# Two-layer modulated hybrid attention with product-key expert lookup over three tiles

A Trainium2 kernel in raw Bass, and a series of changes to it. Each change is traced through the code, then its result is given.

The kernel runs two layers over one prompt tile and two sample tiles of 128 tokens. Each layer does a modulated norm, projections, twelve attention heads, an output projection and sixteen half scores per tile group for the expert search. Expert work is cut into twelve units of 64 pairs: DVE picks experts and forms dot products, Pool prepares the row indices for the gathers, PE adds the weighted rows in `ps_acc`, and ACT copies and evaluates functions. `segments()` pairs one unit's dot products with another unit's row sums, while the dense program of a tile group is stepped alongside, item by item, on PE, ACT and DVE. All order between engines comes from counted semaphores; the PSUM tensors `ps_mm`, `ps_tr`, `ps_mb` and `ps_acc` are shared by many stages.

## The inputs

The reference program's inputs, by name, type and shape:

~~~text
x_prompt: float32 [1, 128, 1024]
x_sample: float32 [1, 256, 1024]
cache_a_k: float32 [1, 2, 128, 2, 64]
cache_a_v: float32 [1, 2, 128, 2, 64]
cache_b_k: float32 [1, 2, 128, 6, 2, 32]
cache_b_v: float32 [1, 2, 128, 6, 64]
c: float32 [1, 1024]
c_ctx: float32 [1024]
ada_w: float32 [2, 1024, 6144]
ada_b: float32 [2, 6144]
norm1_g: float32 [2, 1024]
norm2_g: float32 [2, 1024]
w_in: float32 [2, 1024, 2560]
qn_a: float32 [2, 64]
kn_a: float32 [2, 64]
qn_b: float32 [2, 32]
kn_b: float32 [2, 32]
lam_q1: float32 [2, 32]
lam_k1: float32 [2, 32]
lam_q2: float32 [2, 32]
lam_k2: float32 [2, 32]
subln_g: float32 [2, 64]
out_norm_a: float32 [2, 384]
out_norm_c: float32 [2, 256]
conv_w: float32 [2, 3, 256]
conv_b: float32 [2, 256]
w_out: float32 [2, 1024, 1024]
peer_wq: float32 [2, 1024, 2048]
peer_keys: float32 [2, 8, 2, 128, 128]
peer_u: float32 [2, 16384, 1024]
peer_v: float32 [2, 16384, 1024]
~~~

## The kernel

This version passes the check below. Parts that the changes do not touch are left out, as marked.

~~~python
from contextlib import ExitStack
import numpy as np
import concourse.bass as bass
from concourse import mybir
F32 = mybir.dt.float32
U32 = mybir.dt.uint32
ALU = mybir.AluOpType
ACT = mybir.ActivationFunctionType
AXX = mybir.AxisListType.X
P = 128
DM = 1024
KC = DM // P
DEPTH = 2
T = 3
COND = (1, 0, 0)
P_TILES, S_TILES = (0,), (1, 2)
EPS = 1e-6
HD, DK = 64, 32
A_HEADS, A_KV, B_HEADS, CW = 6, 2, 6, 256
AW, BW = A_HEADS * HD, B_HEADS * HD
QA, KA, VA = 0, AW, AW + A_KV * HD
QB = VA + A_KV * HD
KB, VB = QB + BW, QB + 2 * BW
CI = VB + BW
CB, CC = CI + CW, CI + 2 * CW
DPROJ = CC + CW
GA, GB = (VA - QA) // HD, (VB - QB) // DK
N_KEYS = 128
P_HEADS, TOPK = 8, 16
N_EXPERTS = N_KEYS * N_KEYS
NH = T * P_HEADS
GRID_W, ROPE_BASE = 64, 10000.0
PAST = 128
NB = 512
ADA_CHUNKS = 6 * DM // NB
IN_CHUNKS = DPROJ // NB
OUT_CHUNKS = DM // NB
Q_CHUNKS = P_HEADS * 2 * P // NB
WRING = 2
RING_HOMES = 3
HOMES = WRING + RING_HOMES
HOME_ROWS = KC * NB // DM
UNIT_HEADS = P_HEADS // 2
UNIT = UNIT_HEADS * TOPK
UNITS_ALL = DEPTH * T * 2
RING = 14
LEAD = 14
LAG = 12
QUADS = 4
QROWS = P // QUADS
PER = P // UNIT
PARTS = 4
PART = UNIT // PARTS
SPREAD = PART * QROWS + QROWS
GATE_AT = UNIT - 12
EARLY_ROWS = (1, 5, 7, 11)
ROWS_AT = UNIT - 8
ROWS_HEAD = 2
ROWS_PQ = 9
AHEAD = 2
ROWS = 12
UNITS = A_HEADS + 2 * B_HEADS
HEADS = A_HEADS + B_HEADS
QK_PARTS = 4
QK_CHUNKS = 3
QK_BESIDE = QK_PARTS // (IN_CHUNKS - QK_CHUNKS)
WEIGHTS = {False: dict(norm=9, proj=8, late_proj=4, qk=2.5, keys_t=1.5, tile=6, head=4.2, last=2, out=10, pq=7),
           True: dict(norm=10, proj=9, late_proj=9, qk=3, keys_t=3, tile=8, head=7, last=2, out=9, pq=5)}
def steps(tiles):
    nt = len(tiles)
# ... lines 71 to 76 left out
FIRST_PQ = 2 * AHEAD + 1
def split_at(tiles):
    return len(steps(tiles)) - 16 + FIRST_PQ
def after_out(tiles):
    return steps(tiles).index("out") + OUT_CHUNKS * len(tiles)
SPARSE = 2 * QUADS
EARLY, LATE = (0, UNIT // 2), (UNIT // 2, UNIT)
GELU_A = 0.044715
GELU_B = float(np.sqrt(2.0 / np.pi))
NEG = -3.0e38
PARAMS = {}
# ... lines 88 to 93 left out
N_PARAMS = _at
C_ZERO, C_ID, C_IOTA, C_EPS, C_PLUS = 0, P, 3 * P, 3 * P + TOPK, 3 * P + TOPK + 1
C_PICK = C_PLUS + 3
N_CONST = C_PICK + ROWS
COND_AT, COND_COLS = 5, 5 + QROWS
ROPE_W = 2 * HD + 2 * DK
N_DENSE = 2 * ROPE_W
# ... lines 101 to 128 left out
    def item(self):
        self.due += self.share
        while self.at < len(self.steps) and self.done < self.due - 1e-6:
            self.step()
    def end(self):
        while self.at < len(self.steps):
            self.step()
class Segment:
    def __init__(self, u, v, beside=None, last=False, rows=(0, UNIT)):
        self.u, self.v, self.beside, self.last = u, v, beside, last
        self.first_row, self.end_row = rows
# ... lines 140 to 144 left out
    def rows_added(self, i):
        if self.v is None:
            return None
        if self.u is not None and self.first_row:
            return self.first_row + i // SPARSE * QUADS if i % SPARSE == SPARSE - 1 else None
        return self.first_row + i - self.lag - QUADS + 1 if i % QUADS == QUADS - 1 and i >= self.lag else None
P0, S0, P1, S1 = (0, P_TILES), (0, S_TILES), (1, P_TILES), (1, S_TILES)
def pieces(name):
    if name is None:
        return (), 1
    if name == "start":
        return (Piece(P0, 0, split_at(P_TILES)),), 1
    if name == "s0_first":
        return (Piece(P0, split_at(P_TILES), None, 2.5), Piece(S0, 0, S0_HALF)), UNIT
    if name == "s0_last":
        return (Piece(S0, S0_HALF, after_out(S_TILES)),), UNIT
    if name == "s0_end":
        return (Piece(S0, after_out(S_TILES), split_at(S_TILES)),), UNIT // 2
    if name == "s0_rest":
        return (Piece(S0, split_at(S_TILES)),), REST_ITEMS
    if name == "p1":
        return (Piece(P1),), 3 * UNIT + 20
    if name == "s1_first":
        return (Piece(S1, 0, S1_HALF),), UNIT
    if name == "s1_last":
        return (Piece(S1, S1_HALF, after_out(S_TILES)),), UNIT
    if name == "s1_end":
        return (Piece(S1, after_out(S_TILES), split_at(S_TILES)),), UNIT // 2
    return (Piece(S1, split_at(S_TILES)),), REST_ITEMS
def segments():
    order = (Segment(0, None, "s0_first", True), Segment(1, 0, "s0_last", True),
             Segment(None, 1, "s0_end", True, EARLY), Segment(2, 1, "s0_rest", True, LATE),
            Segment(3, 2, "p1"), Segment(4, 3, "p1"), Segment(5, 4, "p1"), Segment(None, 5, "p1", True),
            Segment(6, None, "s1_first", True), Segment(7, 6, "s1_last", True),
             Segment(None, 7, "s1_end", True, EARLY), Segment(8, 7, "s1_rest", True, LATE),
            Segment(9, 8), Segment(10, 9), Segment(11, 10), Segment(None, 11))
    for g, after in zip(order, order[1:]):
        g.next_u = after.u
    return order
REST_ITEMS = 40
S0_HALF = 23
S1_HALF = 20
def ada(l, first, last):
    return [("ada", l, n) for n in range(first, last)]
def modulation_plan():
    rest = ada(0, 4, ADA_CHUNKS) + ada(1, 0, ADA_CHUNKS)
    kinds = steps(P_TILES)
    heads = kinds.index("head")
    places = [kinds.index("keys_t") - 1] * 2 + list(range(heads, heads + 10)) + [kinds.index("last")]
    prompt, sample = {}, {}
    for at, which in zip(places, rest):
        prompt.setdefault(at, []).append(which)
        if which == ("ada", 0, 9):
            prompt[at].append(("gain", 1))
    keys_t = steps(S_TILES).index("keys_t")
    places = [keys_t - 3] + [keys_t - 2] * 2 + [keys_t - 1] * 2 + [keys_t, keys_t + 1]
    for at, which in zip(places, rest[13:], strict=True):
        sample.setdefault(at, []).append(which)
    sample[places[-1]].append(("gain", 2))
    return {P0: prompt, S0: sample}
FIRST = ada(0, 0, 4) + [("gain", 0)]
PLAN = modulation_plan()
# ... lines 207 to 221 left out
CHUNKS = chunks()
CHUNK = {which: c for c, which in enumerate(CHUNKS)}
FIRST_OUT, FIRST_Q = CHUNK["out", 0, P_TILES, 0], CHUNK["q", 0, P_TILES, 0]
# ... lines 225 to 233 left out
HOME, LATEST = homes()
ADA_ORDER = {which: n for n, which in enumerate(c for c in CHUNKS if c[0] == "ada")}
SAMPLES = [l * T + t for l in range(DEPTH) for t in S_TILES]
HOLD_BEFORE = {2 * tau: tau for tau in SAMPLES}
# ... lines 238 to 257 left out
LOOKUPS = lookups()
PLACE = {which: n for n, which in enumerate(LOOKUPS)}
# ... lines 260 to 269 left out
def pair_of(i):
    return UNIT // QUADS * (i % QUADS) + i // QUADS
def build(nc, x_prompt, x_sample, cache_a_k, cache_a_v, cache_b_k, cache_b_v, cond, ada_w, ada_b, norm_g,
          w_in, params, w_out, peer_wq, peer_keys, peer_u, peer_v, const, dense_const,
          y_prompt, y_sample, new_a_k, new_a_v, new_b_k, new_b_v):
    with ExitStack() as ctx:
        def sb(name, shape, dt=F32):
            return ctx.enter_context(nc.sbuf_tensor(name, shape, dt))
        def psum(name):
            return ctx.enter_context(nc.psum_tensor(name, [P, 2 * NB], F32))
        def sem(name):
            return ctx.enter_context(nc.semaphore(name))
# ... lines 282 to 377 left out
        def mm(i, n=NB):
            return ps_mm[:, (i % 2) * NB:(i % 2) * NB + n]
        def tr(i, n=NB):
            return ps_tr[:, (i % 2) * NB:(i % 2) * NB + n]
        def tight(l, tiles):
            return l > 0 and tiles == P_TILES
        def transposed(l, tiles):
            return ps_mm if tight(l, tiles) else ps_tr
        def keys_at(l, tiles, j):
            return ps_mb[:, NB:2 * NB] if tight(l, tiles) else tr(j)
        def scores_at(l, tiles, g, n):
            return mm(0, n) if tight(l, tiles) else mm(g, n)
        def probs_at(l, tiles, head, n):
            return mm(1, n) if tight(l, tiles) else tr(head, n)
        def key_scores_at(l, tiles, i, n):
            return tr(i, n) if (l, tiles) == P0 else ps_mb[:, (i % 2) * NB:(i % 2) * NB + n]
        def rows_at(unit):
            if unit not in EARLY_ROWS:
                return ps_acc[:, P:2 * P]
            return ps_mm[:, 0:P] if unit == UNITS_ALL - 1 else ps_mb[:, NB:NB + P]
        def early_row(l, tiles):
            unit = l * 2 * T + 1
            return unit if tiles == S_TILES and unit in EARLY_ROWS else None
        def conv_up(l, tiles):
            return ps_mb[:, CW:2 * CW] if tight(l, tiles) else ps_mb[:, NB:NB + CW]
        def buffers(l, tiles):
            return 1 if tight(l, tiles) else 2
        const_loaded = sem("const_loaded")
        x_loaded = sem("x_loaded")
# ... lines 407 to 488 left out
        def probs_slot(head, second=0):
            return 3 + head % 2 if second else head % 3
        def units(head):
            return (head,) if head < A_HEADS else (2 * head - A_HEADS, 2 * head - A_HEADS + 1)
        def nth(l, tiles, per, i):
            return (l * T + tiles[0]) * per + i + 1
        def group_nth(l, tiles, i=0, per=1):
            return (l * 2 + (tiles == S_TILES)) * per + i + 1
        def held(tau):
            return tau // T * len(S_TILES) + tau % T
        def slot_nth(l, tiles, i):
            return l * 4 + (tiles == S_TILES) + i + 1
        def slot(table, n):
            return PLACE[table, n] % RING
        def landed(table, n):
            return (PLACE[table, n] // RING + 1) * 16
# ... lines 505 to 519 left out
        def filled(c):
            return w_full[HOME[c][0]], HOME[c][1] * 16
        @block.sync
        def _(sp):
# ... lines 524 to 542 left out
            def columns(w, n):
                return w.rearrange("(k p) n -> p k n", p=P)[:, :, n * NB:(n + 1) * NB]
# ... lines 545 to 558 left out
            def layer_constants(l):
                if l:
                    sp.wait_ge(ps_done, group_nth(l - 1, S_TILES, 15, 16))
                sp.dma_start(par[:], params[l:l + 1, :].partition_broadcast(P).rearrange("p o n -> p (o n)")).then_inc(params_loaded, 16)
                sp.dma_start(dense[:], dense_const).then_inc(params_loaded, 16)
# ... lines 564 to 587 left out
        def _(pool):
            pool.memset(mods[:].rearrange("p l d -> p (l d)"), 0.0).then_inc(mods_zero, 1)
            def base(tau):
                return float(tau // T * N_EXPERTS)
# ... lines 592 to 598 left out
            def take_unit(unit):
                pool.wait_ge(rows_ready, unit + 1)
                pool.sem_inc(gather_may, 1)
                pool.tensor_scalar(v_rows[:, unit % 2, :], turned_rows[:], base(unit // 2), None, ALU.add).then_inc(rows_taken, 1)
# ... lines 603 to 631 left out
        def _(pe):
            pe.wait_ge(const_loaded, 3 * 16)
            pe.wait_ge(cond_ready, 1)
            def arrived(*which):
                c = CHUNK[which]
                pe.wait_ge(*filled(c))
                return home(c)
# ... lines 639 to 665 left out
            def shift(d):
                return consts[:, C_ID - d:C_ID - d + P]
            def norm(l, tiles, stage):
                for j, t in enumerate(tiles):
                    i = stage * len(tiles) + j
                    broadcast(ps_mb[:], l, t, (GAIN1, GAIN2)[stage]).then_inc(gain_bc, 1)
                    broadcast(ps_mm[:], l, t, (SHIFT1, SHIFT2)[stage]).then_inc(shift_bc, 1)
                    pe.wait_ge(h_ready, nth(l, tiles, 2, i))
                    if j:
                        pe.wait_ge(hT_ready, nth(l, tiles, 2, i - 1))
                    src = merged[:] if stage == 0 else h2[:, t, :]
                    for k in range(KC):
                        last = pe.transpose(transposed(l, tiles)[:, k * P:(k + 1) * P], src[:, k * P:(k + 1) * P], ident)
                    last.then_inc(h_mm, 1)
                    yield "norm"
            def dense_stages(l, tiles):
                w_, nt = work_of[tiles], len(tiles)
                nk = w_.slots
                if l or tiles == S_TILES:
                    pe.wait_ge(ps_ready, group_nth(l, tiles, -1, 16))
                if l and tiles == S_TILES:
                    pe.wait_ge(u_used, l * 2 * T * UNIT)
                yield from norm(l, tiles, 0)
                pe.wait_ge(hT_ready, nth(l, tiles, 2, nt - 1))
                for n in range(IN_CHUNKS):
                    w = arrived("in", l, tiles, n)
                    for j in range(nt):
                        i = n * nt + j
                        if i >= 2:
                            pe.wait_ge(proj_ready, nth(l, tiles, IN_CHUNKS, i - 2))
                        for k in range(KC):
                            last = pe.matmul(mm(i), hT[:, k, j * P:(j + 1) * P], w[:, k, :],
# ... lines 698 to 700 left out
                        if n >= QK_CHUNKS:
                            for _ in range(QK_BESIDE):
                                yield "qk"
                pe.wait_ge(qk_ready, group_nth(l, tiles))
                if tiles == S_TILES:
                    pe.wait_ge(past_loaded, (l + 1) * 64)
# ... lines 707 to 717 left out
                for j, t in enumerate(tiles):
# ... lines 719 to 736 left out
                    def scores(head):
                        for u in units(head):
# ... lines 739 to 744 left out
                            k = w_.kT[lo:lo + n, c, :, :].rearrange("p j n -> p (j n)")
                            pe.matmul(scores_at(l, tiles, g, nk * P), q, k, start=True, stop=True, tile_position=(lo, 0)).then_inc(score_mm, 1)
                    def transpose_probs(head):
                        u = units(head)[0]
                        if head < A_HEADS:
                            pe.wait_ge(exp_ready, nth(l, tiles, UNITS, j * UNITS + u))
                        else:
                            pe.wait_ge(mix_ready, nth(l, tiles, B_HEADS, j * B_HEADS + head - A_HEADS))
                        if head >= buffers(l, tiles):
                            pe.wait_ge(pT_ready, nth(l, tiles, HEADS, j * HEADS + head - buffers(l, tiles)))
                        for s in range(nk):
                            last = pe.transpose(probs_at(l, tiles, head, nk * P)[:, s * P:(s + 1) * P], w_.probs[:, probs_slot(head), s * P:(s + 1) * P], ident)
                        last.then_inc(pT_mm, 1)
                    def weigh_values(head):
                        pe.wait_ge(pT_ready, nth(l, tiles, HEADS, j * HEADS + head))
                        if head == 0:
                            pe.wait_ge(conv_read, nth(l, tiles, 1, j))
                        if head == A_HEADS and j == nt - 1 and early_row(l, tiles) is not None:
                            pe.wait_ge(rows_ready, early_row(l, tiles) + 1)
                        for s in range(nk):
                            if head < A_HEADS:
                                col, kv = head * HD, (head // 3) * HD
                                v = proj[:, s, VA + kv:VA + kv + HD] if s < nt else w_.past_va[:, kv:kv + HD]
                            else:
                                hb = (head - A_HEADS) * HD
                                col = NB + hb
                                v = proj[:, s, VB + hb:VB + hb + HD] if s < nt else w_.past_vb[:, hb:hb + HD]
                            last = pe.matmul(ps_mb[:, col:col + HD], w_.probsT[:, head % 2, s * P:(s + 1) * P], v,
                                             start=(s == 0), stop=(s == nk - 1))
                        last.then_inc(pv_done, 1)
                    scores(0)
                    yield "tile"
                    for head in range(HEADS):
                        if head + 1 < HEADS and not tight(l, tiles):
                            scores(head + 1)
                        if head >= 1:
# ... lines 781 to 783 left out
                        if head >= 2:
                            weigh_values(head - 2)
                        if early_row(l, tiles) is not None and j == nt - 1 and head == ROWS_HEAD:
                            turn_rows(early_row(l, tiles))
                        yield "head"
                    transpose_probs(HEADS - 1)
                    weigh_values(HEADS - 2)
                    weigh_values(HEADS - 1)
                    yield "last"
                    pe.wait_ge(merged_ready, nth(l, tiles, 1, j))
                    pe.wait_ge(pT_ready, nth(l, tiles, HEADS, (j + 1) * HEADS - 1))
                    for k in range(KC):
                        last = pe.transpose(transposed(l, tiles)[:, k * P:(k + 1) * P], merged[:, k * P:(k + 1) * P], ident)
                    last.then_inc(mergedT_mm, 1)
                    yield "tile"
                pe.wait_ge(mergedT_ready, nth(l, tiles, 1, nt - 1))
                for n in range(OUT_CHUNKS):
                    w = arrived("out", l, tiles, n)
                    for j, t in enumerate(tiles):
                        i = n * nt + j
                        if i >= 2:
                            pe.wait_ge(x_mixed, nth(l, tiles, OUT_CHUNKS, i - 2))
                        for k in range(KC):
                            pe.matmul(mm(i), hT[:, k, j * P:(j + 1) * P], w[:, k, :], start=(k == 0), stop=(k == KC - 1))
                        broadcast(ps_mb[:, (i % 2) * NB:(i % 2 + 1) * NB], l, t, GATE1, n0=n, n=1).then_inc(out_mm, 1)
                        yield "out"
                pe.wait_ge(x_mixed, nth(l, tiles, OUT_CHUNKS, OUT_CHUNKS * nt - 1))
                yield from norm(l, tiles, 1)
                pe.wait_ge(hT_ready, nth(l, tiles, 2, 2 * nt - 1))
                pe.wait_ge(keys_ready, group_nth(l, tiles))
                yield "qk"
                def half_scores(i):
                    pe.wait_ge(pq_ready, group_nth(l, tiles, i, 16))
                    if i >= 2:
                        pe.wait_ge(ps_ready, group_nth(l, tiles, i - 2, 16))
                    if (l, tiles) == P1 and i == ROWS_PQ:
                        pe.wait_ge(rows_ready, 2 * T)
                    for j in range(nt):
                        last = pe.matmul(key_scores_at(l, tiles, i, nt * P)[:, j * P:(j + 1) * P], pqT[:, i % 4, j * P:(j + 1) * P], keysT[:, i, :],
                                         start=True, stop=True)
                    last.then_inc(ps_done, 1)
                for i in range(16):
                    if i % 4 == 0:
                        w = arrived("q", l, tiles, i // 4)
                    if i >= 2:
                        pe.wait_ge(pq_ready, group_nth(l, tiles, i - 2, 16))
                    for k in range(KC):
                        last = pe.matmul(mm(i, nt * P), w[:, k, (i % 4) * P:(i % 4 + 1) * P], hT[:, k, 0:nt * P],
                                         start=(k == 0), stop=(k == KC - 1))
                    last.then_inc(pq_mm, 1)
                    if i:
                        half_scores(i - 1)
                    if (l, tiles) == P1 and i == ROWS_PQ:
                        pe.wait_ge(ps_ready, group_nth(l, tiles, i - 2, 16))
                        turn_rows(2 * T - 1)
                    if i == 15:
                        half_scores(15)
                    yield "pq"
            def turn_rows(unit):
                pe.wait_ge(picks_ready, (unit + 1) * UNIT_HEADS)
                chosen = picks[:, unit % 4].rearrange("p z h k -> p (z h k)")
                pe.transpose(rows_at(unit), chosen, ident).then_inc(rows_mm, 1)
            def turn(unit):
                tau, half = unit // 2, unit % 2
                made["turned"] += 1
                pe.wait_ge(mod_added, DEPTH * ADA_CHUNKS)
                pe.wait_ge(coef_ready, unit + 1)
                if half:
                    pe.wait_ge(acc_copied, tau + 1)
                elif tau:
                    pe.wait_ge(x_fed, tau)
                pe.transpose(ps_acc[:, 0:P], coef[:].rearrange("p z k -> p (z k)"), ident).then_inc(turned_mm, 1)
                if unit not in EARLY_ROWS:
                    turn_rows(unit)
            def add_rows(unit, i):
                if i == 0:
                    pe.wait_ge(rows_ready, unit + 1)
                if i % PART == 0:
                    pe.wait_ge(cols_ready, unit * PARTS + i // PART + 1)
# ... lines 863 to 873 left out
            def gate_sum_rows(tau):
                pe.wait_ge(acc_added, tau + 1)
                broadcast(ps_acc[:], tau // T, tau % T, GATE2).then_inc(gate2_bc, 1)
            for which in FIRST:
                modulate(which)
            programs = stage_programs(modulate, dense_stages)
            start_beside("start", programs).end()
            side, of = start_beside(None, programs), None
            for g in segments():
                if g.beside != of:
                    of = g.beside
                    side = start_beside(of, programs)
                if g.begins:
                    turn(g.v)
                for i in range(g.items):
                    side.item()
                    if g.u == UNITS_ALL - 1 and i == ROWS_AT:
                        pe.wait_ge(pq_ready, group_nth(*S1, 15, 16))
                        turn_rows(g.u)
                    r = g.rows_added(i)
                    if r is not None:
                        add_rows(g.v, r)
                for r in range(UNIT - g.lag if g.begins else UNIT, UNIT, QUADS):
                    add_rows(g.v, r)
                if g.ends and g.v % 2:
                    gate_sum_rows(g.v // 2)
                if g.last:
                    side.end()
        @block.scalar
        def _(act):
# ... lines 904 to 906 left out
            def modulate(which):
                pass
            def norm(l, tiles, stage):
                for j, t in enumerate(tiles):
                    step.after(act.activation(scratch[:, 0:DM], x[:, t, :], ACT.Square, accum_out=sumsq[:, j:j + 1]))
                nt = len(tiles)
                act.activation(rstd[:, 0:nt], sumsq[:, 0:nt], ACT.Sqrt, bias=eps, scale=1.0 / DM).then_inc(rms_root, 1)
                for j in range(nt):
                    act.wait_ge(h_mm, nth(l, tiles, 2, stage * nt + j))
                    act.activation(hT[:, :, j * P:(j + 1) * P], transposed(l, tiles)[:].rearrange("p (k n) -> p k n", k=KC),
                                   ACT.Copy).then_inc(hT_ready, 1)
                    yield "norm"
            def dense_stages(l, tiles):
# ... lines 920 to 926 left out
                if l or tiles == S_TILES:
                    act.wait_ge(ps_ready, group_nth(l, tiles, -1, 16))
                yield from norm(l, tiles, 0)
                def qk_roots():
                    for j in range(nt - 1):
                        yield
                    act.wait_ge(qk_meansq, group_nth(l, tiles))
                    act.activation(qk_root[:, 0:nt], qk_ms[:, 0:nt], ACT.Sqrt).then_inc(qk_rooted, 1)
                    if tiles == P_TILES:
# ... lines 936 to 959 left out
                for j in range(nt):
                    act.wait_ge(qT_mm, nth(l, tiles, 1, j))
                    act.activation(w_.qT, transposed(l, tiles)[:, 0:6 * P].rearrange("p (c n) -> p c n", c=6), ACT.Copy).then_inc(qT_ready, 1)
                    def exps(head):
                        for second, u in enumerate(units(head)):
# ... lines 965 to 968 left out
                            if second and head - 2 >= A_HEADS:
                                act.wait_ge(mix_ready, nth(l, tiles, B_HEADS, j * B_HEADS + head - 2 - A_HEADS))
                            act.activation(w_.probs[:, probs_slot(head, second), 0:nk * P], scores_at(l, tiles, g, nk * P), ACT.Exp, bias=negmax[:, u:u + 1],
                                           accum_out=rowsum[:, u:u + 1]).then_inc(exp_ready, 1)
# ... lines 973 to 1007 left out
                act.activation(keysT.rearrange("p i n -> p (i n)"),
                               home(c).rearrange("p k n -> p (k n)")[:, 0:2 * P_HEADS * P],
                               ACT.Copy).then_inc(keys_ready, 1)
                yield "qk"
                def copy_scores(i):
                    act.wait_ge(ps_done, group_nth(l, tiles, i, 16))
                    h, c = i // 2, i % 2
                    to = peer_scores.rearrange("p (t h) m -> p t h m", t=T)[:, tiles[0]:tiles[0] + nt, h, c * N_KEYS:(c + 1) * N_KEYS]
                    act.activation(to, key_scores_at(l, tiles, i, nt * P).rearrange("p (t n) -> p t n", t=nt), ACT.Copy).then_inc(ps_ready, 1)
                for i in range(16):
                    act.wait_ge(pq_mm, group_nth(l, tiles, i, 16))
                    if i >= 4:
                        act.wait_ge(ps_done, group_nth(l, tiles, i - 4, 16))
                    act.activation(pqT[:, i % 4, 0:nt * P], mm(i, nt * P), ACT.Copy).then_inc(pq_ready, 1)
                    if i:
                        copy_scores(i - 1)
                    if (l, tiles) == P1 and i == ROWS_PQ:
                        copy_rows(2 * T - 1)
                    if i == 15:
                        copy_scores(i)
                    yield "pq"
            def gate_exps(unit):
                act.wait_ge(gate_diff, unit + 1)
                act.activation(gates_of(unit), poly[:], ACT.Exp).then_inc(gate_exp, 1)
            def gelu_tanh(unit):
                act.wait_ge(poly_ready, unit + 1)
                act.activation(poly[:], poly[:], ACT.Tanh, scale=GELU_B).then_inc(tanh_ready, 1)
            def copy_rows(unit):
                act.wait_ge(rows_mm, unit + 1)
                if unit:
                    act.wait_ge(rows_taken, unit)
                for j in range(PER):
                    rows = slice(j * UNIT, (j + 1) * UNIT)
                    last = act.activation(turned_rows[rows, :], rows_at(unit)[rows, j:P:PER], ACT.Copy)
                last.then_inc(rows_ready, 1)
            def copy_turned(unit):
                if unit not in EARLY_ROWS:
                    copy_rows(unit)
                act.wait_ge(turned_mm, unit + 1)
                if unit:
                    act.wait_ge(cols_ready, unit * PARTS)
                act.activation(turned[:], ps_acc[:, 0:P], ACT.Copy).then_inc(turned_ready, 1)
            def spread(unit, part):
                n = unit * PARTS + part
                if part == 0:
                    act.wait_ge(turned_ready, unit + 1)
                if n >= 2:
                    act.wait_ge(v_used, (n - 1) * PART)
                else:
                    act.wait_ge(cols_zero, 1)
                for j in range(PER):
                    rows = slice(j * UNIT, (j + 1) * UNIT)
                    at = QROWS - PER + j
                    cols = coef_cols[rows, n % 2, at:at + PART * QROWS]
                    cols = cols.rearrange("p (g r z) -> p g r z", g=QUADS, z=QROWS)[:, :, :, 0]
                    src = turned[rows, :].rearrange("p (g r z) -> p g r z", g=QUADS, z=PER)
                    src = src[:, :, part * PART // QUADS:(part + 1) * PART // QUADS, j]
                    last = act.activation(cols, src, ACT.Copy)
                last.then_inc(cols_ready, 1)
            def hold_rows(tau):
                act.wait_ge(u_used, 2 * tau * UNIT)
                act.wait_ge(h_ready, nth(tau // T, S_TILES, 2, 2 * len(S_TILES) - 1))
                act.activation(ps_tr[:], h2[:, tau % T, :], ACT.Copy).then_inc(h_held, 1)
            def copy_sum(unit):
                act.wait_ge(v_used, (unit + 1) * UNIT)
                act.wait_ge(u_used, (unit + 2) * UNIT)
                act.activation(h2[:, unit // 2 % T, :], ps_acc[:], ACT.Copy).then_inc(acc_copied, 1)
            for which in FIRST:
                modulate(which)
# ... lines 1077 to 1079 left out
            for g in segments():
                if g.beside != of:
                    of = g.beside
                    side = start_beside(of, programs)
                if g.begins:
                    copy_turned(g.v)
                    spread(g.v, 0)
                    spread(g.v, 1)
                elif g.v is not None:
                    spread(g.v, PARTS - 1)
                for i in range(g.items):
                    side.item()
                    if g.u is not None and i == GATE_AT:
                        gate_exps(g.u)
                    if g.u == UNITS_ALL - 1 and i == ROWS_AT:
                        copy_rows(g.u)
                    if g.begins and i in (PART + 1 + g.lag, 2 * PART + 1 + g.lag):
                        spread(g.v, (i - g.lag) // PART + 1)
                if g.u is not None:
                    gelu_tanh(g.u)
                held_next = HOLD_BEFORE.get(g.next_u)
                if held_next is not None and not g.last:
                    hold_rows(held_next)
                if g.ends and g.v % 2 == 0:
                    copy_sum(g.v)
                if g.last:
                    side.end()
                    if held_next is not None:
                        hold_rows(held_next)
        @block.vector
        def _(dve):
# ... lines 1111 to 1118 left out
            def modulate(which):
# ... lines 1120 to 1132 left out
                if n:
                    dve.wait_ge(mod_added, n)
                dve.tensor_tensor(half, half, ps_acc[:, n % 2 * NB:(n % 2 + 1) * NB], ALU.add).then_inc(mod_added, 1)
            def norm(l, tiles, stage):
                nt = len(tiles)
                dve.wait_ge(rms_root, group_nth(l, tiles, stage, 2))
                step.after(dve.reciprocal(rstd[:, 0:nt], rstd[:, 0:nt]))
                for j, t in enumerate(tiles):
                    i = stage * nt + j
                    h = merged[:] if stage == 0 else h2[:, t, :]
                    dve.wait_ge(gain_bc, nth(l, tiles, 2, i))
                    if stage == 0:
                        if j:
                            dve.wait_ge(h_mm, nth(l, tiles, 2, i - 1))
                    step.after(dve.scalar_tensor_tensor(out=h, in0=x[:, t, :], scalar=rstd[:, j:j + 1], in1=ps_mb[:],
                                                        op0=ALU.mult, op1=ALU.mult))
                    dve.wait_ge(shift_bc, nth(l, tiles, 2, i))
                    dve.tensor_tensor(h, h, ps_mm[:], ALU.add).then_inc(h_ready, 1)
                    yield "norm"
            def dense_stages(l, tiles):
# ... lines 1153 to 1166 left out
                def queries_and_keys():
# ... lines 1168 to 1177 left out
                    yield
                    dve.wait_ge(qk_rooted, group_nth(l, tiles))
                    step.after(dve.reciprocal(qk_root[:, 0:nt], qk_root[:, 0:nt]))
                    for j, t in enumerate(tiles):
                        va = proj[:, j, 0:VA].rearrange("p (g d) -> p g d", d=HD)
                        vb = proj[:, j, QB:VB].rearrange("p (g d) -> p g d", d=DK)
                        def rowwise(v, gain):
                            return gain.unsqueeze(1).broadcast_to(v.shape)
# ... lines 1186 to 1229 left out
                for j, t in enumerate(tiles):
                    def maxima(head):
                        for u in units(head):
                            dve.wait_ge(score_mm, nth(l, tiles, UNITS, j * UNITS + u))
                            dve.tensor_reduce(negmax[:, u:u + 1], scores_at(l, tiles, j * UNITS + u, nk * P), AXX, ALU.max,
                                              negate=True).then_inc(negmax_ready, 1)
                    def mix(head):
                        u = units(head)[0]
# ... lines 1238 to 1309 left out
                for i in range(16):
                    yield "pq"
            def route(n):
                tau, h = n // P_HEADS, n % P_HEADS
                p = tau % 2
                scores = peer_scores[:, tau % T * P_HEADS + h, :]
                top = pair_top[:, p, h, :]
                tiles = S_TILES if tau % T else P_TILES
                dve.wait_ge(ps_ready, group_nth(tau // T, tiles, 2 * h + 1, 16))
                dve.sem_inc(search_may, 1)
                for lo, src in ((0, scores), (8, st_rest)):
                    for c in range(2):
                        last = dve.max(half_top[:, c, lo:lo + 8], src[:, c * N_KEYS:(c + 1) * N_KEYS])
                    step.before_search(last)
                    yield
                    for c in range(2):
                        half = src[:, c * N_KEYS:(c + 1) * N_KEYS]
                        last = dve.max_index(half_idx[:, c, lo:lo + 8], half_top[:, c, lo:lo + 8], half)
                    if lo == 0:
                        for c in range(2):
                            half = src[:, c * N_KEYS:(c + 1) * N_KEYS]
                            last = dve.match_replace(st_rest[:, c * N_KEYS:(c + 1) * N_KEYS], half_top[:, c, 0:8], half, NEG)
                    step.before_search(last)
                    yield
                step.before_search(dve.tensor_tensor(cand, half_top[:, 0].unsqueeze(2).broadcast_to(cand.shape),
                                                     half_top[:, 1].unsqueeze(1).broadcast_to(cand.shape), ALU.add))
                yield
                flat = cand.rearrange("p a b -> p (a b)")
                step.before_search(dve.max(top[:, 0:8], flat))
                dve.max_index(pair_pos[:, 0:8], top[:, 0:8], flat)
                step.before_search(dve.match_replace(st_rest, top[:, 0:8], flat, NEG))
                yield
                step.before_search(dve.max(top[:, 8:16], st_rest))
                step.after(dve.max_index(pair_pos[:, 8:16], top[:, 8:16], st_rest))
                yield
                dve.tensor_scalar(pair_ab[:, 0], pair_pos[:], 4, None, ALU.logical_shift_right)
                step.after(dve.tensor_scalar(pair_ab[:, 1], pair_pos[:], TOPK - 1, None, ALU.bitwise_and))
                step.after(dve.tensor_tensor(hit[:], iota16.unsqueeze(1).unsqueeze(1).broadcast_to(hit.shape),
                                             pair_ab[:].unsqueeze(3).broadcast_to(hit.shape), ALU.is_equal))
                step.after(dve.tensor_tensor(hit[:], hit[:], half_idx[:].unsqueeze(2).broadcast_to(hit.shape), ALU.mult))
                step.after(dve.tensor_reduce(pair_key[:], hit[:], AXX, ALU.add))
                if h == 0 and tau >= 2:
                    dve.wait_ge(rows_mm, 2 * (tau - 1))
                to = picks[:, n // UNIT_HEADS % 4, :, h % UNIT_HEADS, :]
                key = pair_key[:].unsqueeze(2).broadcast_to([P, 2, PER, TOPK])
                dve.scalar_tensor_tensor(out=to, in0=key[:, 0], scalar=float(N_KEYS), in1=key[:, 1],
                                         op0=ALU.mult, op1=ALU.add).then_inc(picks_ready, 1)
# ... lines 1357 to 1377 left out
            def coefficients(unit):
                a = dots[:, unit % 2]
                dve.wait_ge(u_used, (unit + 1) * UNIT)
                step.after(dve.tensor_tensor(poly[:], a, a, ALU.mult))
                step.after(dve.tensor_scalar(poly[:], poly[:], GELU_A, 1.0, ALU.mult, ALU.add))
                dve.tensor_tensor(poly[:], poly[:], a, ALU.mult).then_inc(poly_ready, 1)
                step.after(dve.scalar_tensor_tensor(out=a, in0=a, scalar=0.5, in1=gates_of(unit),
                                                    op0=ALU.mult, op1=ALU.mult))
                dve.wait_ge(tanh_ready, unit + 1)
                if unit:
                    dve.wait_ge(turned_mm, unit)
                dve.scalar_tensor_tensor(out=coef[:], in0=poly[:].unsqueeze(1).broadcast_to(coef.shape), scalar=1.0,
                                         in1=a.unsqueeze(1).broadcast_to(coef.shape), op0=ALU.add, op1=ALU.mult).then_inc(coef_ready, 1)
            def feed(tau):
                t = tau % T
                dve.wait_ge(acc_copied, tau + 1)
                dve.wait_ge(v_used, 2 * (tau + 1) * UNIT)
                dve.tensor_tensor(h2[:, t, :], h2[:, t, :], ps_acc[:], ALU.add).then_inc(acc_added, 1)
                dve.wait_ge(acc_added, tau + 1)
                dve.wait_ge(gate2_bc, tau + 1)
                step.after(dve.tensor_tensor(h2[:, t, :], h2[:, t, :], ps_acc[:], ALU.mult))
                dve.tensor_tensor(x[:, t, :], x[:, t, :], h2[:, t, :], ALU.add).then_inc(x_fed, 1)
# ... lines 1400 to 1405 left out
            for g in segments():
                if g.beside != of:
                    of = g.beside
                    side = start_beside(of, programs)
                for i in range(g.items):
                    if g.u is not None and i == 0:
                        for _ in routing:
                            pass
                        while routed < g.u * UNIT_HEADS + AHEAD:
                            for _ in route(routed):
                                pass
                            routed += 1
                    if g.u is None:
                        side.item()
                        continue
                    head = g.u * UNIT_HEADS + i // TOPK + AHEAD
                    if i % TOPK == TOPK // 2 and head == routed and (head % P_HEADS or head // P_HEADS % T == 2):
                        for _ in routing:
                            pass
                        routing = route(routed)
                        routed += 1
                    next(routing, None)
                    if i == GATE_AT:
                        gate_diffs(g.u)
                    if i == GATE_AT + 4:
                        gates(g.u)
                    dot(g.u * UNIT + i)
                    side.item()
                if g.u is not None:
                    coefficients(g.u)
                if g.last:
                    side.end()
                    if g.beside == "p1":
                        for _ in range(P_HEADS):
                            for _ in route(routed):
                                pass
                            routed += 1
                if g.ends and g.v % 2:
                    feed(g.v // 2)
def rope_tables():
    tokens = np.arange(2 * P)
    parts = []
    for dim in (HD, DK):
        quarter = dim // 4
        inv = np.float32(ROPE_BASE) ** (-np.arange(quarter, dtype=np.float32) / np.float32(quarter))
        cos, sin = [], []
        for pos in (tokens // GRID_W, tokens % GRID_W):
            angle = pos.astype(np.float32)[:, None] * inv
            cos += [np.cos(angle)] * 2
            sin += [-np.sin(angle), np.sin(angle)]
        parts += [np.concatenate(cos, 1), np.concatenate(sin, 1)]
    return np.concatenate(parts, 1).astype(np.float32)
# ... lines 1458 to 1476 left out
def kernel(**inputs):
# ... lines 1478 to 1488 left out
    arrays["ada_b"] = np.tile(a["ada_b"].reshape(DEPTH, 6, DM), (1, 2, 1))
# ... lines 1490 to 1506 left out
    aps = {n: nc.dram_tensor(n, v.shape, mybir.dt.from_np(v.dtype), kind="ExternalInput").ap() for n, v in arrays.items()}
    aps |= {n: nc.dram_tensor(n, s, F32, kind="ExternalOutput").ap() for n, s in outs.items()}
# ... lines 1509 to 1512 left out
~~~

## The check

Each version is built for the chip and then run in the instruction-level simulator with its race detector on. The run must end, and the outputs must be finite and agree with the reference within bounds. A version can fail by a data race (a PSUM bank conflict among them), a semaphore race, a deadlock, NaN or inf, wrong values, a read of memory that it has not written, or a refusal by the build. The simulator fills memory that was never written with NaN and refuses most reads of bytes that still belong to an earlier tile.

## Change 1, to the kernel above

~~~diff
--- before.py
+++ after.py
@@ -55,8 +55,7 @@
 GATE_AT = UNIT - 12
 EARLY_ROWS = (1, 5, 7, 11)
 ROWS_AT = UNIT - 8
-ROWS_HEAD = 2
-ROWS_PQ = 9
+ROWS_HEAD = 7
 AHEAD = 2
 ROWS = 12
 UNITS = A_HEADS + 2 * B_HEADS
@@ -392,9 +391,7 @@
         def key_scores_at(l, tiles, i, n):
             return tr(i, n) if (l, tiles) == P0 else ps_mb[:, (i % 2) * NB:(i % 2) * NB + n]
         def rows_at(unit):
-            if unit not in EARLY_ROWS:
-                return ps_acc[:, P:2 * P]
-            return ps_mm[:, 0:P] if unit == UNITS_ALL - 1 else ps_mb[:, NB:NB + P]
+            return ps_mm[:, NB - P:NB] if unit in EARLY_ROWS else ps_acc[:, P:2 * P]
         def early_row(l, tiles):
             unit = l * 2 * T + 1
             return unit if tiles == S_TILES and unit in EARLY_ROWS else None
@@ -685,6 +682,7 @@
                     pe.wait_ge(ps_ready, group_nth(l, tiles, -1, 16))
                 if l and tiles == S_TILES:
                     pe.wait_ge(u_used, l * 2 * T * UNIT)
+                    pe.wait_ge(rows_ready, l * 2 * T)
                 yield from norm(l, tiles, 0)
                 pe.wait_ge(hT_ready, nth(l, tiles, 2, nt - 1))
                 for n in range(IN_CHUNKS):
@@ -759,8 +757,6 @@
                         pe.wait_ge(pT_ready, nth(l, tiles, HEADS, j * HEADS + head))
                         if head == 0:
                             pe.wait_ge(conv_read, nth(l, tiles, 1, j))
-                        if head == A_HEADS and j == nt - 1 and early_row(l, tiles) is not None:
-                            pe.wait_ge(rows_ready, early_row(l, tiles) + 1)
                         for s in range(nk):
                             if head < A_HEADS:
                                 col, kv = head * HD, (head // 3) * HD
@@ -797,6 +793,8 @@
                     last.then_inc(mergedT_mm, 1)
                     yield "tile"
                 pe.wait_ge(mergedT_ready, nth(l, tiles, 1, nt - 1))
+                if early_row(l, tiles) is not None:
+                    pe.wait_ge(rows_ready, early_row(l, tiles) + 1)
                 for n in range(OUT_CHUNKS):
                     w = arrived("out", l, tiles, n)
                     for j, t in enumerate(tiles):
@@ -816,8 +814,6 @@
                     pe.wait_ge(pq_ready, group_nth(l, tiles, i, 16))
                     if i >= 2:
                         pe.wait_ge(ps_ready, group_nth(l, tiles, i - 2, 16))
-                    if (l, tiles) == P1 and i == ROWS_PQ:
-                        pe.wait_ge(rows_ready, 2 * T)
                     for j in range(nt):
                         last = pe.matmul(key_scores_at(l, tiles, i, nt * P)[:, j * P:(j + 1) * P], pqT[:, i % 4, j * P:(j + 1) * P], keysT[:, i, :],
                                          start=True, stop=True)
@@ -833,9 +829,6 @@
                     last.then_inc(pq_mm, 1)
                     if i:
                         half_scores(i - 1)
-                    if (l, tiles) == P1 and i == ROWS_PQ:
-                        pe.wait_ge(ps_ready, group_nth(l, tiles, i - 2, 16))
-                        turn_rows(2 * T - 1)
                     if i == 15:
                         half_scores(15)
                     yield "pq"
@@ -887,8 +880,7 @@
                     turn(g.v)
                 for i in range(g.items):
                     side.item()
-                    if g.u == UNITS_ALL - 1 and i == ROWS_AT:
-                        pe.wait_ge(pq_ready, group_nth(*S1, 15, 16))
+                    if g.u in EARLY_ROWS and g.u % (2 * T) == 2 * T - 1 and i == ROWS_AT:
                         turn_rows(g.u)
                     r = g.rows_added(i)
                     if r is not None:
@@ -1021,8 +1013,6 @@
                     act.activation(pqT[:, i % 4, 0:nt * P], mm(i, nt * P), ACT.Copy).then_inc(pq_ready, 1)
                     if i:
                         copy_scores(i - 1)
-                    if (l, tiles) == P1 and i == ROWS_PQ:
-                        copy_rows(2 * T - 1)
                     if i == 15:
                         copy_scores(i)
                     yield "pq"
@@ -1091,7 +1081,7 @@
                     side.item()
                     if g.u is not None and i == GATE_AT:
                         gate_exps(g.u)
-                    if g.u == UNITS_ALL - 1 and i == ROWS_AT:
+                    if g.u in EARLY_ROWS and g.u % (2 * T) == 2 * T - 1 and i == ROWS_AT:
                         copy_rows(g.u)
                     if g.begins and i in (PART + 1 + g.lag, 2 * PART + 1 + g.lag):
                         spread(g.v, (i - g.lag) // PART + 1)
~~~

The change keeps the rows of every unit in `EARLY_ROWS` in `ps_mm[:, NB - P:NB]`, turns units 5 and 11 at `ROWS_AT`, sets `ROWS_HEAD` to 7 and moves the `rows_ready` waits. Two things are to be checked: whether all earlier uses of those columns have ended when `turn_rows` writes them, and whether `copy_rows` has read them before PE writes them again.

`rows_at(1)` is now `ps_mm[:, NB - P:NB]`, columns 384 to 511, the end of the first 2 KiB bank of `ps_mm`. S0 scores go to `mm(g, n)`, and an even `g` starts at column 0 of that bank. With two projected blocks and one past block, `nk * P` is 384, so the columns are disjoint. The Trainium skill's page on PSUM forbids two engines in one bank and quadrant at once, whatever the bytes.

At `head == ROWS_HEAD`, now 7, of the last tile, `scores(8)` is already issued for units 10 and 11. Unit 10 has index 18 + 10 = 28, which is even. Its matmul brings `score_mm` to 18 + 28 + 1 = 47, all that `maxima` awaits. PE then enters `turn_rows(1)`, which awaits `picks_ready` at 8, a count raised by `route` and not by `maxima`. DVE's `tensor_reduce` and PE's transpose therefore meet unordered in the bank.

The `rows_ready` wait before the `"out"` chunks guards their 512-column writes, and it stands behind this pair. Unit 5 shares the bank with P1's `mm(i, nt * P)`, but only in layer 1, so unit 1 races first.

Verdict: it fails with a data race.

Result: the version failed with a data race.

~~~text
PsumBankConflict: PSUM bank conflict (core 0): DVE READ(ps_mm) and the earlier PE WRITE(ps_mm) both use PSUM bank 4, partitions 0-31, and nothing orders them: the earlier instruction is PE instruction #814 and engine DVE is only synchronized with PE instructions through #806. Two engines may not access one 2048-byte PSUM bank within the same 32-partition quadrant at the same time, reads included and whether or not their bytes overlap (here partitions 0-127 on PE and 0-127 on DVE): the bank is one single-ported RAM per partition and the hardware does not arbitrate. On trn2 the NEFF runs to completion and NRT reports TRAINIUM_NC_ERROR_TYPE_PSUM_COLLISION (NRT_EXEC_COMPLETED_WITH_ERR, code 1004), a colliding read can return corrupted data and a colliding Activation or DVE write is mostly dropped; measured for every pairing of a PE write, an Activation read or write and a DVE read or write in one block, clean across quadrants and across banks. Order the two with a semaphore wait, or put them on different banks. (neuron-cc's scheduler fences such pairs, in a pass concourse does not run; Tile serializes the accesses to each PSUM bank.)
[cut]
~~~

## Change 2, to the kernel above

This one passes the check and is taken as given; a later change starts from it.

~~~diff
--- before.py
+++ after.py
@@ -759,8 +759,6 @@
                         pe.wait_ge(pT_ready, nth(l, tiles, HEADS, j * HEADS + head))
                         if head == 0:
                             pe.wait_ge(conv_read, nth(l, tiles, 1, j))
-                        if head == A_HEADS and j == nt - 1 and early_row(l, tiles) is not None:
-                            pe.wait_ge(rows_ready, early_row(l, tiles) + 1)
                         for s in range(nk):
                             if head < A_HEADS:
                                 col, kv = head * HD, (head // 3) * HD
@@ -797,6 +795,8 @@
                     last.then_inc(mergedT_mm, 1)
                     yield "tile"
                 pe.wait_ge(mergedT_ready, nth(l, tiles, 1, nt - 1))
+                if early_row(l, tiles) is not None:
+                    pe.wait_ge(rows_ready, early_row(l, tiles) + 1)
                 for n in range(OUT_CHUNKS):
                     w = arrived("out", l, tiles, n)
                     for j, t in enumerate(tiles):
~~~

## Change 3, on top of change 2

~~~diff
--- before.py
+++ after.py
@@ -392,9 +392,7 @@
         def key_scores_at(l, tiles, i, n):
             return tr(i, n) if (l, tiles) == P0 else ps_mb[:, (i % 2) * NB:(i % 2) * NB + n]
         def rows_at(unit):
-            if unit not in EARLY_ROWS:
-                return ps_acc[:, P:2 * P]
-            return ps_mm[:, 0:P] if unit == UNITS_ALL - 1 else ps_mb[:, NB:NB + P]
+            return ps_mm[:, NB - P:NB] if unit in EARLY_ROWS else ps_acc[:, P:2 * P]
         def early_row(l, tiles):
             unit = l * 2 * T + 1
             return unit if tiles == S_TILES and unit in EARLY_ROWS else None
@@ -685,6 +683,7 @@
                     pe.wait_ge(ps_ready, group_nth(l, tiles, -1, 16))
                 if l and tiles == S_TILES:
                     pe.wait_ge(u_used, l * 2 * T * UNIT)
+                    pe.wait_ge(rows_ready, l * 2 * T)
                 yield from norm(l, tiles, 0)
                 pe.wait_ge(hT_ready, nth(l, tiles, 2, nt - 1))
                 for n in range(IN_CHUNKS):
@@ -816,8 +815,6 @@
                     pe.wait_ge(pq_ready, group_nth(l, tiles, i, 16))
                     if i >= 2:
                         pe.wait_ge(ps_ready, group_nth(l, tiles, i - 2, 16))
-                    if (l, tiles) == P1 and i == ROWS_PQ:
-                        pe.wait_ge(rows_ready, 2 * T)
                     for j in range(nt):
                         last = pe.matmul(key_scores_at(l, tiles, i, nt * P)[:, j * P:(j + 1) * P], pqT[:, i % 4, j * P:(j + 1) * P], keysT[:, i, :],
                                          start=True, stop=True)
@@ -833,9 +830,6 @@
                     last.then_inc(pq_mm, 1)
                     if i:
                         half_scores(i - 1)
-                    if (l, tiles) == P1 and i == ROWS_PQ:
-                        pe.wait_ge(ps_ready, group_nth(l, tiles, i - 2, 16))
-                        turn_rows(2 * T - 1)
                     if i == 15:
                         half_scores(15)
                     yield "pq"
@@ -887,8 +881,7 @@
                     turn(g.v)
                 for i in range(g.items):
                     side.item()
-                    if g.u == UNITS_ALL - 1 and i == ROWS_AT:
-                        pe.wait_ge(pq_ready, group_nth(*S1, 15, 16))
+                    if g.u in EARLY_ROWS and g.u % (2 * T) == 2 * T - 1 and i == ROWS_AT:
                         turn_rows(g.u)
                     r = g.rows_added(i)
                     if r is not None:
@@ -1021,8 +1014,6 @@
                     act.activation(pqT[:, i % 4, 0:nt * P], mm(i, nt * P), ACT.Copy).then_inc(pq_ready, 1)
                     if i:
                         copy_scores(i - 1)
-                    if (l, tiles) == P1 and i == ROWS_PQ:
-                        copy_rows(2 * T - 1)
                     if i == 15:
                         copy_scores(i)
                     yield "pq"
@@ -1091,7 +1082,7 @@
                     side.item()
                     if g.u is not None and i == GATE_AT:
                         gate_exps(g.u)
-                    if g.u == UNITS_ALL - 1 and i == ROWS_AT:
+                    if g.u in EARLY_ROWS and g.u % (2 * T) == 2 * T - 1 and i == ROWS_AT:
                         copy_rows(g.u)
                     if g.begins and i in (PART + 1 + g.lag, 2 * PART + 1 + g.lag):
                         spread(g.v, (i - g.lag) // PART + 1)
~~~

The change moves the early rows to `ps_mm[:, NB - P:NB]`, turns and copies units 5 and 11 at `ROWS_AT`, and adds a `rows_ready` wait before layer 1's `S_TILES` norm. Two things are to be checked: whether score matmuls after `ROWS_HEAD` stay outside those columns until `copy_rows` has read them, and whether P1 leaves them unused from unit 5's `turn_rows` onward.

`ROWS_HEAD` is 2, and `rows_at(1)` is `ps_mm[:, NB - P:NB]`, columns 384 to 511 of the first `ps_mm` bank. S0 scores use `mm(g, nk * P)`, 384 columns from the start of a bank, so no score matmul touches the early row's bytes. The bank is still shared by every even index, and the Trainium skill's PSUM page makes bank and quadrant, not bytes, the unit of collision.

In the last tile `scores(2)` is issued at step 1; unit 2 has index 18 + 2 = 20, in that bank. ACT's `ACT.Exp` on it raises `exp_ready` to 18 + 20 + 1 = 39. PE awaits 39 in `transpose_probs(2)`. Those calls run one head behind, as the closing `transpose_probs(HEADS - 1)` shows, so that wait belongs to step 3. At step 2 `turn_rows(1)` awaits only `picks_ready` at 8, which `route` raises. PE's transpose can write the bank while ACT still reads it.

For unit 5, `ROWS_AT` falls at item 185 of P1's 212, and P1's closing `"pq"` steps use `mm(i, nt * P)` without a `rows_ready` wait. That is layer 1; unit 1 races first.

Verdict: it fails with a data race.

Result: the version failed with a data race.

~~~text
PsumBankConflict: PSUM bank conflict (core 0): PE WRITE(ps_mm) and the earlier Activation READ(ps_mm) both use PSUM bank 4, partitions 0-31, and nothing orders them: the earlier instruction is Activation instruction #152 and engine PE is only synchronized with Activation instructions through #151. Two engines may not access one 2048-byte PSUM bank within the same 32-partition quadrant at the same time, reads included and whether or not their bytes overlap (here partitions 0-127 on Activation and 0-127 on PE): the bank is one single-ported RAM per partition and the hardware does not arbitrate. On trn2 the NEFF runs to completion and NRT reports TRAINIUM_NC_ERROR_TYPE_PSUM_COLLISION (NRT_EXEC_COMPLETED_WITH_ERR, code 1004), a colliding read can return corrupted data and a colliding Activation or DVE write is mostly dropped; measured for every pairing of a PE write, an Activation read or write and a DVE read or write in one block, clean across quadrants and across banks. Order the two with a semaphore wait, or put them on different banks. (neuron-cc's scheduler fences such pairs, in a pass concourse does not run; Tile serializes the accesses to each PSUM bank.)
[cut]
~~~

## Change 4, to the kernel above

~~~diff
--- before.py
+++ after.py
@@ -53,10 +53,9 @@
 PART = UNIT // PARTS
 SPREAD = PART * QROWS + QROWS
 GATE_AT = UNIT - 12
-EARLY_ROWS = (1, 5, 7, 11)
+EARLY_ROWS = (1, 7, 11)
 ROWS_AT = UNIT - 8
 ROWS_HEAD = 2
-ROWS_PQ = 9
 AHEAD = 2
 ROWS = 12
 UNITS = A_HEADS + 2 * B_HEADS
@@ -163,27 +162,23 @@
     if name == "s0_rest":
         return (Piece(S0, split_at(S_TILES)),), REST_ITEMS
     if name == "p1":
-        return (Piece(P1),), 3 * UNIT + 20
-    if name == "s1_first":
-        return (Piece(S1, 0, S1_HALF),), UNIT
+        return (Piece(P1),), 2 * UNIT + 36
     if name == "s1_last":
-        return (Piece(S1, S1_HALF, after_out(S_TILES)),), UNIT
+        return (Piece(S1, 0, after_out(S_TILES)),), UNIT
     if name == "s1_end":
         return (Piece(S1, after_out(S_TILES), split_at(S_TILES)),), UNIT // 2
     return (Piece(S1, split_at(S_TILES)),), REST_ITEMS
 def segments():
     order = (Segment(0, None, "s0_first", True), Segment(1, 0, "s0_last", True),
              Segment(None, 1, "s0_end", True, EARLY), Segment(2, 1, "s0_rest", True, LATE),
-            Segment(3, 2, "p1"), Segment(4, 3, "p1"), Segment(5, 4, "p1"), Segment(None, 5, "p1", True),
-            Segment(6, None, "s1_first", True), Segment(7, 6, "s1_last", True),
-             Segment(None, 7, "s1_end", True, EARLY), Segment(8, 7, "s1_rest", True, LATE),
+             Segment(3, 2, "p1"), Segment(4, 3, "p1"), Segment(5, 4, "p1", True), Segment(6, 5),
+             Segment(7, 6, "s1_last", True), Segment(None, 7, "s1_end", True, EARLY), Segment(8, 7, "s1_rest", True, LATE),
             Segment(9, 8), Segment(10, 9), Segment(11, 10), Segment(None, 11))
     for g, after in zip(order, order[1:]):
         g.next_u = after.u
     return order
 REST_ITEMS = 40
 S0_HALF = 23
-S1_HALF = 20
 def ada(l, first, last):
     return [("ada", l, n) for n in range(first, last)]
 def modulation_plan():
@@ -816,8 +811,6 @@
                     pe.wait_ge(pq_ready, group_nth(l, tiles, i, 16))
                     if i >= 2:
                         pe.wait_ge(ps_ready, group_nth(l, tiles, i - 2, 16))
-                    if (l, tiles) == P1 and i == ROWS_PQ:
-                        pe.wait_ge(rows_ready, 2 * T)
                     for j in range(nt):
                         last = pe.matmul(key_scores_at(l, tiles, i, nt * P)[:, j * P:(j + 1) * P], pqT[:, i % 4, j * P:(j + 1) * P], keysT[:, i, :],
                                          start=True, stop=True)
@@ -833,9 +826,6 @@
                     last.then_inc(pq_mm, 1)
                     if i:
                         half_scores(i - 1)
-                    if (l, tiles) == P1 and i == ROWS_PQ:
-                        pe.wait_ge(ps_ready, group_nth(l, tiles, i - 2, 16))
-                        turn_rows(2 * T - 1)
                     if i == 15:
                         half_scores(15)
                     yield "pq"
@@ -1021,8 +1011,6 @@
                     act.activation(pqT[:, i % 4, 0:nt * P], mm(i, nt * P), ACT.Copy).then_inc(pq_ready, 1)
                     if i:
                         copy_scores(i - 1)
-                    if (l, tiles) == P1 and i == ROWS_PQ:
-                        copy_rows(2 * T - 1)
                     if i == 15:
                         copy_scores(i)
                     yield "pq"
@@ -1419,7 +1407,7 @@
                         side.item()
                         continue
                     head = g.u * UNIT_HEADS + i // TOPK + AHEAD
-                    if i % TOPK == TOPK // 2 and head == routed and (head % P_HEADS or head // P_HEADS % T == 2):
+                    if i % TOPK == TOPK // 2 and head == routed and (head % P_HEADS or head // P_HEADS in (2, 3, 5)):
                         for _ in routing:
                             pass
                         routing = route(routed)
@@ -1435,11 +1423,6 @@
                     coefficients(g.u)
                 if g.last:
                     side.end()
-                    if g.beside == "p1":
-                        for _ in range(P_HEADS):
-                            for _ in route(routed):
-                                pass
-                            routed += 1
                 if g.ends and g.v % 2:
                     feed(g.v // 2)
 def rope_tables():
~~~

The change drops unit 5 from `EARLY_ROWS`, ends P1 within unit 5's segment, merges units 5 and 6 into one segment, and starts S1 beside unit 7. Two things are to be checked: whether P1's `ps_ready` counts can arrive when `route` first needs unit 6's scores, and whether `picks_ready` for unit 7 can arrive while PE waits in `turn_rows` within `"s1_last"`.

P1 now gets `2 * UNIT + 36` = 164 items, so it ends with item 35 of unit 5's segment. Unit 6 starts at head 24 = 5·4 + 40//16 + 2, so DVE starts `route(24)` at item 40; 24//8 is 3, in the tuple. It awaits `ps_ready` at 32 + 2 = 34. DVE's P1 steps are all issued by then, and `copy_scores` awaits only PE's `ps_done`, which `half_scores` raises after ACT's `pq_ready` and `ps_ready`, so the count climbs to 48 without a later DVE step.

`picks_ready` at 32 comes from `route(31)`, started at item 24 of unit 7's segment. After seven yields it ends at item 31, before that item's `side.item()`. DVE thus needs at most 31/64 of `"s1_last"` and the rest of one step, whose weight is at most 10. `turn_rows(7)` stands at head 2 of the second tile. With the `False` weights at least 146.8 precedes it and 90 remains; with `True`, at least 246 and 116. PE reaches it past 60 percent, so DVE needs no PE step behind it.

At unit 11, item 40 names head 48, but 48//8 = 6 is not in the tuple, so no head past 47 is routed. Unit 5's rows go through `turn(5)` and `copy_turned(5)`.

Verdict: it passes the check.

Result: the version passed the check.
